# Gated FFN, chunked gated delta-rule mixer, second FFN, final RMS norm

A Trainium2 kernel in Tile, and a series of changes to it. Each change is traced through the code, then its result is given.

The kernel keeps activations channel-major in half-token tiles of `[P, HALF]` and runs its large products as seven-product Strassen-Winograd schemes, each operand split into a `hi` and a `lo` float32r part. Weights arrive by DMA into `raw` tiles, are split into `whi` and `wlo`, and are multiplied by TensorE into PSUM, while a task list runs loads and splits ahead of the matmuls. The mixer builds per-chunk matrices in `build`, inverts the diagonal blocks in `solve`, and scans over eight chunks, with generators interleaving this work with projections and convolutions. Tile assigns slots at first write and generates the semaphores from tracked accesses, and `tc.keep_in_program_order` fixes the order of selected instructions.

## The inputs

The reference program's inputs, by name, type and shape:

~~~text
x: float32 [1, 1024, 1024]
ffn1_norm: float32 [1, 1024]
ffn1_w_in: float32 [1, 1024, 5632]
ffn1_w_out: float32 [1, 2816, 1024]
mix_norm: float32 [1, 1024]
w_mix_in: float32 [1, 1024, 3592]
conv_short_w: float32 [1, 3, 512]
conv_out_norm: float32 [1, 512]
gdn_conv_w: float32 [1, 4, 1536]
gdn_A_log: float32 [1, 4]
gdn_dt_bias: float32 [1, 4]
gdn_out_norm: float32 [1, 128]
w_mix_out: float32 [1, 1024, 1024]
ffn2_norm: float32 [1, 1024]
ffn2_w_in: float32 [1, 1024, 5632]
ffn2_w_out: float32 [1, 2816, 1024]
final_norm: float32 [1024]
~~~

## The kernel

This version passes the check below. Parts that the changes do not touch are left out, as marked.

~~~python
from contextlib import ExitStack
import concourse.bass as bass
import concourse.tile as tile
from concourse import mybir
from concourse._compat import with_exitstack
F32 = mybir.dt.float32
F32R = mybir.dt.float32r
AF = mybir.ActivationFunctionType
ALU = mybir.AluOpType
P = 128
D = 1024
T = 1024
KT = D // P
KH = KT // 2
HALF = 512
NH = T // HALF
FF = 2816
NJ = FF // P
NK = NJ // 2
HEADS = 4
C = 128
NCH = T // C
CPH = NCH // NH
EPS = 1e-6
SLOTS = 56
RAWS = 8
WBUFS = 7
TEMPS = 21
AHEAD_PREP, AHEAD_LOAD = 4, 9
BLK = 32
NB = C // BLK
PACE = (2.7, 2.05)
EARLY = 5
INSIDE = 2
SUM_STEP = 4
C_ID, C_LE, C_GT, C_ONE = 0, 128, 256, 384
C_IND = 512
C_PN = C_IND + 2
C_PP = C_PN + 8
NCONST = C_PP + 8
V_N = {"ffn1": 0, "mix": 8, "ffn2": 16, "final": 24}
V_CS = 32
V_CO = V_CS + 12
V_GC = V_CO + 4
V_AL = V_GC + 48
V_DT = V_AL + 4
V_GN = V_DT + 4
NVEC = V_GN + 1
# ... lines 49 to 67 left out
):
    nc = tc.nc
    PS = bass.MemoryType.PSUM
    const = ctx.enter_context(tc.tile_pool(name="const", bufs=1))
    dram = ctx.enter_context(tc.tile_pool(name="dram", bufs=1, space=bass.MemoryType.DRAM))
    wp = ctx.enter_context(tc.tile_pool(name="wp", bufs=1))
    xp = ctx.enter_context(tc.tile_pool(name="xp", bufs=1))
    def slot(dt, name):
        return xp.tile([P, HALF], dt, name=name, tag="s", bufs=SLOTS)
    def raw_tile(name="raw"):
        return wp.tile([P, HALF], F32, name=name, tag="raw", bufs=RAWS)
    def tt_tile(name):
        return wp.tile([P, HALF], F32, name=name, tag="tt", bufs=4)
    def load(src):
        raw = raw_tile()
        tc.keep_in_program_order(nc.sync.dma_start(out=raw, in_=src))
        return raw
    def split(src, alloc, names=("hi", "lo")):
        hi = alloc(F32R, names[0])
        lo = alloc(F32R, names[1])
        tc.keep_in_program_order(nc.scalar.copy(out=hi, in_=src))
        nc.vector.tensor_tensor(out=lo, in0=src, in1=hi.bitcast(F32), op=ALU.subtract)
        return hi, lo
    def wsplit(src):
        return split(src, lambda dt, name: wp.tile([P, HALF], dt, name=name, tag=name, bufs=WBUFS), ("whi", "wlo"))
    def pool_tt(out, in0, in1, op):
        tc.keep_in_program_order(nc.gpsimd.tensor_tensor(out=out, in0=in0, in1=in1, op=op))
    def dve_tt(out, in0, in1, op):
        nc.vector.tensor_tensor(out=out, in0=in0, in1=in1, op=op)
    tasks, done_to = [], [0, 0, 0]
    def task(run=None, prep=None, load=None):
        tasks.append((load, prep, run))
    def run_tasks(to=None, between=None):
        to = len(tasks) if to is None else to
        while done_to[2] < to:
            stage = 2
            if done_to[1] < min(done_to[2] + AHEAD_PREP + 1, len(tasks)):
                stage = 0 if done_to[0] < min(done_to[1] + AHEAD_LOAD - AHEAD_PREP + 1, len(tasks)) else 1
            f = tasks[done_to[stage]][stage]
            done_to[stage] += 1
            if f is not None:
                f()
            if stage < 2:
                continue
            if between is not None:
                between()
    scope = {}
    def psum(tag="ps"):
        bufs = {"ps": 8, "mm": 4, "aux": 4}[tag]
        return scope["ps"].tile([P, 512], F32, name=f"ps_{tag}", tag=tag, bufs=bufs)
    def temp4(dt, name):
        return scope["temp"](dt, name)
    def temp(dt, name):
        return temp4(dt, name)[:, 3:HALF + 3]
    vs = const.tile([P, NVEC], F32, name="vs")
    nc.scalar.dma_start(out=vs, in_=vec)
    cs = const.tile([P, NCONST], F32, name="cs")
    early = const.tile([P, 1], F32, name="early")
    nc.vector.memset(early, 0.0)
    nc.scalar.activation(out=early, in_=early, func=AF.Square)
    one = const.tile([P, 1], F32, name="one")
    nc.vector.memset(one, 1.0)
    ident = cs[:, C_ID:C_ID + P]
    le = cs[:, C_LE:C_LE + P]
    gt = cs[:, C_GT:C_GT + P]
    ones = cs[:, C_ONE:C_ONE + P]
    ind2 = cs[:, C_IND:C_IND + 2]
    pneg = cs[:, C_PN:C_PN + 8]
    ppn = cs[:, C_PP:C_PP + 8]
    def vcol(i):
        return vs[:, i:i + 1]
    def heads(ap):
        return ap.rearrange("p (h i) -> p h i", h=HEADS)
    def over_heads(ap):
        return ap.unsqueeze(1).broadcast_to([ap.shape[0], HEADS, ap.shape[1]])
    def along(ap, n=P):
        return ap.unsqueeze(2).broadcast_to([P, ap.shape[1], n])
    count, queue = [0], []
    def later(n, f):
        queue.append((count[0] + n, f))
# ... lines 148 to 158 left out
    def prod(ps, w, xs, start):
        for k in range(KH):
            ks = slice(k * P, (k + 1) * P)
            mm3(ps, w[0][:, ks], w[1][:, ks], xs[k][0], xs[k][1], start and k == 0, k == KH - 1)
    class Norm:
        def __init__(self, hh, bank="ps"):
            self.hh, self.acc, self.rb, self.bank, self.waiting = hh, None, None, bank, []
        def square(self, d, eng=None):
            sq = temp(F32, "sq") if self.acc is not None else slot(F32, "nacc")
            nc.scalar.activation(out=sq, in_=self.hh[d], func=AF.Square)
            if self.acc is not None:
                (eng or nc.gpsimd).tensor_tensor(out=self.acc, in0=self.acc, in1=sq, op=ALU.add)
            else:
                self.acc = sq
        def factor(self, total):
            ms = const.tile([P, 4], F32, name="ms", tag="ms", bufs=2)
            nc.vector.tensor_scalar(out=ms, in0=total, scalar1=1.0 / D, scalar2=EPS, op0=ALU.mult, op1=ALU.add)
            self.rs = const.tile([P, 4], F32, name="rs", tag="rs", bufs=4)
            nc.gpsimd.tensor_tensor(out=self.rs, in0=ms, in1=pneg[:, 0:4], op=ALU.pow)
        def reduce(self):
            cp = psum(self.bank)
            for b in range(4):
                tc.keep_in_program_order(
                    nc.tensor.matmul(out=cp[:, b:b + 1], lhsT=self.acc[:, b * P:(b + 1) * P], rhs=ones[:, 0:1],
                                     start=True, stop=True))
            self.factor(cp[:, 0:4])
        def as_they_land(self, idle):
            idle(34)
            for d in range(KT):
                sq = slot(F32, "sq")
                tc.keep_in_program_order(nc.scalar.activation(out=sq, in_=self.hh[d], func=AF.Square))
                if d:
                    nc.vector.tensor_tensor(out=self.acc, in0=self.acc, in1=sq, op=ALU.add)
                else:
                    self.acc = sq
            cp = psum(self.bank)
            for b in range(4):
                tc.keep_in_program_order(
                    nc.tensor.matmul(out=cp[:, b:b + 1], lhsT=self.acc[:, b * P:(b + 1) * P], rhs=one,
                                     start=True, stop=True))
            idle(6)
            self.factor(cp[:, 0:4])
        def row_square(self, i, tile_):
            if i == 0:
                self.tot = const.tile([P, 8], F32, name="tot")
            tc.keep_in_program_order(
                nc.scalar.activation(out=tile_, in_=tile_, func=AF.Square, accum_out=self.tot[:, i:i + 1]))
        def by_rows(self):
            tv = self.tot.rearrange("p (b i) -> p b i", i=2)
            both = const.tile([P, 4], F32, name="both")
            nc.vector.tensor_tensor(out=both, in0=tv[:, :, 0], in1=tv[:, :, 1], op=ALU.add)
            self.factor(both)
        def spread(self, pinned=True):
            self.rb = psum(self.bank)
            for b in range(4):
                tc.keep_in_program_order(
                    nc.tensor.transpose(out=self.rb[:, b * P:(b + 1) * P],
                                        in_=self.rs[:, b:b + 1].broadcast_to([P, P]), identity=ident))
            for f in self.waiting:
                f()
        def after(self, n, m):
            later(n, self.reduce)
            later(n + m, self.spread)
# ... lines 222 to 226 left out
    class Blocks:
        def __init__(self, h, which):
            self.h, self.g = h, V_N[which]
            self.s4, self.pending = [], []
            self.b = {n: [None] * KH for n in ("A11", "A12", "S1", "nS2", "S3", "S4", "A22")}
        def gain(self, d):
            return vcol(self.g + d)
        def norm1(self, rb, d):
            hd_ = self.h[0][d]
            nc.vector.scalar_tensor_tensor(out=hd_, in0=hd_, scalar=self.gain(d), in1=rb,
                                           op0=ALU.mult, op1=ALU.mult)
        def split1(self, d):
            self.b["A11" if d < KH else "A12"][d % KH] = split(self.h[0][d], slot)
# ... lines 240 to 245 left out
        def need(self, k):
            while self.b["S1"][k] is None:
                self.pending.pop(0)()
        def sums(self, part, rb):
            h, b = self.h, self.b
            def first(k):
                s1, s2 = h[1][k], h[0][k]
                nc.vector.tensor_tensor(out=s1, in0=s1, in1=rb, op=ALU.mult)
                nc.vector.tensor_tensor(out=s2, in0=s2, in1=s1, op=ALU.subtract)
                b["S1"][k] = split(s1, slot)
                b["nS2"][k] = split(s2, slot)
            if part == 0:
                self.pending = [lambda k=k: first(k) for k in range(KH)]
                self.need(0)
                for k in range(1, KH):
                    later(SUM_STEP * k, lambda k=k: self.need(k))
            if part == 1:
                for k in range(KH):
                    a22, s2 = h[1][k + KH], h[0][k]
                    nc.vector.scalar_tensor_tensor(out=a22, in0=a22, scalar=self.gain(k + KH), in1=rb,
                                                   op0=ALU.mult, op1=ALU.mult)
                    s4 = temp(F32, "s4")
                    self.s4.append(s4)
                    nc.vector.tensor_tensor(out=s4, in0=h[0][k + KH], in1=s2, op=ALU.add)
                    nc.vector.tensor_tensor(out=s2, in0=s2, in1=a22, op=ALU.add)
                    b["S3"][k] = split(s2, slot)
            if part == 2:
                for k in range(KH):
                    b["A22"][k] = split(h[1][k + KH], slot)
                for k in range(KH):
                    b["S4"][k] = split(self.s4[k], slot)
    class Pair:
        def __init__(self, x, srcs, first, done):
            self.x, self.srcs, self.first, self.done = x, srcs, first, done
            self.r, self.t, self.w, self.pinned, self.tt = {}, {}, {}, False, pool_tt
        def get(self, *names):
            for n in names:
                row, col_ = int(n[1]) - 1, int(n[2]) - 1
                self.r[n] = load(self.srcs[col_][:, row * HALF:(row + 1) * HALF])
        def ready(self, n, src=None):
            self.w[n] = wsplit(self.r[n] if src is None else src)
        def tsum(self, n, p, q, op):
            self.t[n] = tt_tile(n)
            self.tt(self.t[n], p, q, op)
            self.ready(n, self.t[n])
        def run_p1(self):
            self.x_ps = psum()
            prod(self.x_ps, self.w.pop("B11"), self.x.b["A11"], True)
            self.copy_p1()
# ... lines 295 to 299 left out
        def run_p2(self):
            prod(self.x_ps, self.w.pop("B21"), self.x.b["A12"], False)
            self.done("C11", self.first(self.x_ps))
        def head1(self):
            return self.run_p1, lambda: self.ready("B11"), lambda: self.get("B11")
        def head2(self):
            return self.run_p2, lambda: self.ready("B21"), lambda: self.get("B21")
# ... lines 307 to 320 left out
            def inner(a):
                return a[:, 3:HALF + 3]
# ... lines 323 to 331 left out
            def run_p5():
                self.z = psum()
                prod(self.z, self.w.pop("T1"), self.x.b["S1"], True)
# ... lines 335 to 407 left out
    G_BLOCKS = ("A11", "A12", "A22", "S1", "nS2", "S3", "S4")
    def ffn_in(x, norms, w_in, name, start=None):
        gs = {}
        g_dr = {n: [dram.tile([P, HALF], F32, name=f"{name}{n}{k}") for k in range(NK)] for n in G_BLOCKS}
        def put(n, k, g):
            nc.sync.dma_start(out=g_dr[n][k], in_=g)
# ... lines 414 to 442 left out
    def ffn_out(acc, fill, g_dr, w_out, t1_done, t2_done, by_tile=False):
        tsum = {}
        rows = {"B11": (0, 0), "B12": (0, 1), "B21": (1, 0), "B22": (1, 1)}
        def get(n, k):
            row, c = rows[n]
            return load(w_out[2 * k + row][:, c * HALF:(c + 1) * HALF])
        def step(banks, a, b, k, start, held=None):
# ... lines 450 to 455 left out
            def tsums(n, p, q, op):
                tsum[n, k] = slot(F32, n)
                pool_tt(tsum[n, k], p, q, op)
            def ready():
                if b == "B11":
                    tsums("T1", r["B12"], r["B11"], ALU.subtract)
                if b == "B22":
                    tsums("T3", r["B22"], r["B12"], ALU.subtract)
                if b == "nT2":
                    tsums("nT2", tsum["T1", k], r["B22"], ALU.subtract)
                if b == "T4":
                    t = tsum[b, k] = tsum.pop(("nT2", k))
                    pool_tt(t, t, r["B21"], ALU.add)
                ops["x"] = split(r["x"], temp, ("ghi", "glo"))
                ops["w"] = wsplit(tsum[b, k] if b[0] != "B" else r[b])
            def run():
                if start and k == 0:
                    banks[:] = [psum() for _ in range(KH)]
                for d in range(KH):
                    one(d, k == NK - 1)
            def one(d, stop):
                x, w = ops["x"], ops["w"]
                ds = slice(d * P, (d + 1) * P)
# ... lines 479 to 484 left out
        def product(banks, a, b, start, *to, then=None, after=None, by_tile=False):
            held = []
            for k in range(NK):
                step(banks, a, b, k, start, held if by_tile and k >= NK - KH else None)
                if KH <= k < KT:
                    for tile_ in {"A11": ((0, k - KH),), "A12": ((1, k - KH),), "nS2": ((0, k), (1, k))}.get(a, ()):
                        task(lambda tile_=tile_: fill(*tile_))
            def add(ds=range(KH)):
                for d in ds:
                    for n in to:
                        c = acc[0 if n in ("C11", "C12") else 1][d + (KH if n in ("C12", "C22") else 0)]
                        nc.vector.scalar_tensor_tensor(out=c, in0=banks[d], scalar=0.5, in1=c,
                                                       op0=ALU.mult, op1=ALU.add)
                    if then is not None:
                        then(d)
                if after is not None:
                    after()
            if not by_tile:
                task(add)
                return
            for d in range(KH):
                task(lambda d=d: [one(d, i == KH - 1) for i, one in enumerate(held)] and add([d]))
        ba, bb = [], []
        product(ba, "A11", "B11", True, "C11")
        product(bb, "A12", "B21", True, "C11")
        product(ba, "nS2", "nT2", False, "C21")
        product(bb, "S4", "B22", True, "C12")
        product(ba, "S1", "T1", False, "C12", "C22", after=t1_done)
        product(bb, "S3", "T3", True, "C21", "C22", then=lambda d: t2_done(d + KH))
        product(ba, "A22", "T4", True, "C21", then=t2_done, by_tile=by_tile)
    def scoped(stack, name, temps=0):
        scope["sb"] = stack.enter_context(tc.tile_pool(name=name, bufs=1))
        scope["ps"] = stack.enter_context(tc.tile_pool(name=name + "ps", bufs=1, space=PS))
        scope["temp"] = lambda dt, n: scope["sb"].tile([P, HALF + 4], dt, name=n, tag="t", bufs=temps)
    def residual(src):
        tiles = [[None] * KT for _ in range(NH)]
        def fill(hf, d):
            tiles[hf][d] = slot(F32, "h")
            nc.sync.dma_start(out=tiles[hf][d], in_=src[hf][d])
        return tiles, fill
    h = [[slot(F32, "h") for d in range(KT)] for hf in range(NH)]
    h_dr = [[dram.tile([P, HALF], F32, name=f"h_dr{hf}{d}") for d in range(KT)] for hf in range(NH)]
    with ExitStack() as stack:
        scoped(stack, "f1", TEMPS)
        x = Blocks(h, "ffn1")
        norms = [Norm(h[hf]) for hf in range(NH)]
        def get_x(hf, *ds):
            for d in ds:
                tc.keep_in_program_order(nc.sync.dma_start(out=h[hf][d], in_=xT[hf, d]))
        def first_heads(pairs):
            early = pairs[:EARLY]
            four = early[:4]
            for p in early:
                p.pinned = True
            get_x(0, *range(KT))
            tc.keep_in_program_order(nc.sync.dma_start(out=cs, in_=cst))
            for p in four:
                p.get("B11")
            rows2 = []
            for b in range(KH):
                for i in range(2):
                    rows2.append(slot(F32, "xtok"))
                    tc.keep_in_program_order(nc.sync.dma_start(out=rows2[-1], in_=xtok[b][:, i, :]))
            zero = const.tile([P, HALF], mybir.dt.bfloat16, name="zero")
            nc.vector.memset(zero, 0.0)
            idle_ps = psum()
            def idle(n):
                for _ in range(n):
                    tc.keep_in_program_order(
                        nc.tensor.matmul(out=idle_ps, lhsT=zero[:, 0:P], rhs=zero, start=True, stop=True))
            norms[0].as_they_land(idle)
            norms[0].spread()
            idle(5)
            for p in four:
                p.x_ps = psum()
                p.ready("B11")
            def first(k):
                x.norm1(norms[0].rb, k)
                x.split1(k)
                norms[1].row_square(k, rows2[k])
            def run(k):
                for p in four:
                    w, ks = p.w["B11"], slice(k * P, (k + 1) * P)
                    mm3(p.x_ps, w[0][:, ks], w[1][:, ks], *x.b["A11"][k], k == 0, k == KH - 1)
                if k == KH - 1:
                    for p in four:
                        p.w.pop("B11")
                        p.copy_p1()
                    norms[1].spread()
            for k in range(KH):
                first(k)
# ... lines 576 to 609 left out
        rb2 = const.tile([P, HALF], F32, name="rb2")
        nm[1].then(lambda: nc.scalar.copy(out=rb2, in_=nm[1].rb))
        wba2 = const.tile([P, 12, 16], F32R, name="wba2")
        def split_ba():
            wba = const.tile([P, 12, 8], F32, name="wba")
# ... lines 615 to 618 left out
        ba = const.tile([P, NCH, 8], F32, name="ba")
# ... lines 620 to 628 left out
        def finish_ba(hf, bas):
            pt = psum()
            for c in range(CPH):
                nc.tensor.transpose(out=pt[:, c * 16:(c + 1) * 16], in_=bas[0:16, c * C:(c + 1) * C],
                                    identity=ident[0:16, 0:16])
            ptv = pt[:, 0:16 * CPH].rearrange("p (c e) -> p c e", e=16)
            bl = const.tile([P, CPH, 8], F32, name="bl", tag="bl", bufs=1)
            nc.vector.tensor_copy(out=bl, in_=ptv[:, :, 8:16])
            bah = ba[:, hf * CPH:(hf + 1) * CPH, :]
            nc.vector.tensor_tensor(out=bah, in0=ptv[:, :, 0:8], in1=bl, op=ALU.add)
            if hf == 1:
                gates()
        def small(name, n=NCH * HEADS):
            return const.tile([P, n], F32, name=name, tag=name)
        def ch(ap):
            return ap.rearrange("p (c e) -> p c e", e=HEADS)
        ghi, glo = (const.tile([P, NCH * HEADS], F32R, name=n) for n in ("ghi", "glo"))
        mask = const.tile([P, 2 * P], F32R, name="mask")
        tc.keep_in_program_order(nc.vector.tensor_copy(out=mask[:, 0:P], in_=gt))
        tc.keep_in_program_order(nc.vector.tensor_copy(out=mask[:, P:2 * P], in_=ones))
        yfull, x64s = [], []
        for i in range(2):
            yf = const.tile([P, HEADS * P], F32, name=f"yf{i}")
            nc.gpsimd.memset(yf, 0.0)
            yfull.append(yf)
            xs = const.tile([64, HEADS * 64], F32, name=f"x64{i}")
            nc.gpsimd.memset(xs, 0.0)
            x64s.append(xs)
        beta = small("beta")
        gcol = small("gcol")
        def gates():
            nc.scalar.activation(out=ch(beta), in_=ba[:, :, 0:4], func=AF.Exp, scale=-1.0)
            nc.vector.tensor_scalar(out=beta, in0=beta, scalar1=1.0, scalar2=None, op0=ALU.add)
            nc.vector.reciprocal(out=beta, in_=beta)
# ... lines 663 to 690 left out
        qkv_dr = [[dram.tile([CPH, P, HEADS, C], F32, name=f"qkv_dr{g}{hf}") for hf in range(NH)] for g in range(3)]
        v_dr = [dram.tile([P, HALF + 3], F32, name=f"v_dr{n}") for n in range(HEADS)]
        u_dr = [dram.tile([P, HALF + 3], F32, name=f"u_dr{n}") for n in range(12)]
# ... lines 694 to 730 left out
        def get_unit():
            if loaded:
                ahead.append([wsplit(r) for r in loaded.pop(0)])
# ... lines 734 to 739 left out
    z_dr = [dram.tile([P, HEADS, HALF], F32, name=f"z_dr{hf}") for hf in range(NH)]
    y_dr = [[[dram.tile([P, 2, HALF], F32, name=f"y_dr{part}{hf}{pr}") for pr in range(2)]
             for hf in range(NH)] for part in range(2)]
    with ExitStack() as stack:
        scoped(stack, "mx")
        mx = scope["sb"]
        def halo(dt, name):
            return mx.tile([P, HALF + 4], dt, name=name, tag="halo", bufs=5)
# ... lines 748 to 757 left out
        def rings(**counts):
            n = 0
            for name, b in counts.items():
                ring[name] = gd_tiles[n:n + b]
                n += b
        def gt_tile(name, bufs=None):
            if name not in ring:
                return mx.tile([P, HEADS * P], F32, name=name, tag=name, bufs=bufs)
            used[name] = used.get(name, -1) + 1
            return ring[name][used[name] % len(ring[name])]
        def col(name, n=HEADS):
            return mx.tile([P, n], F32, name=name, tag=name, bufs=2)
        def per_head(ps, lhs, rhs, start=True, stop=True):
            for t in range(HEADS):
                sl = slice(t * P, (t + 1) * P)
                nc.tensor.matmul(out=ps[:, sl], lhsT=lhs[:, sl], rhs=rhs[:, sl], start=start, stop=stop)
        def flip(src):
            ps = psum("aux")
            for t in range(HEADS):
                sl = slice(t * P, (t + 1) * P)
                nc.tensor.transpose(out=ps[:, sl], in_=src[:, sl], identity=ident)
            return ps
        def cols(a, c):
            return a[:, c * HEADS:(c + 1) * HEADS]
        def hd(ap):
            return ap.rearrange("p (h i) -> p h i", h=HEADS)
        def small_tile(name, bufs=2):
            return mx.tile([P, HEADS * BLK], F32, name=name, tag=name, bufs=bufs)
        def rows(r, n=BLK):
            return slice(r * BLK, r * BLK + n)
        def blocks(ps, pairs, lhs, rhs):
            for src, dst in pairs:
                for t in range(HEADS):
                    nc.tensor.matmul(out=ps[rows(dst), t * BLK:(t + 1) * BLK], lhsT=lhs(t, src, dst),
                                     rhs=rhs(t, src), start=True, stop=True,
                                     tile_position=(src * BLK, dst * BLK))
        def compact(a):
            return lambda t, r, *_: a[rows(r), t * BLK:(t + 1) * BLK]
        chunk = {}
        per_chunk = {n: small(n) for n in ("bk2", "gl", "qn", "qn2")}
        stash = [{n: dram.tile([P, HEADS * P], F32, name=f"st_{n}{c}") for n in ("kg", "qg", "v", "kd", "at", "lt")}
                 for c in range(NCH)]
        diag_l = [dram.tile([CPH, HEADS, P, BLK], F32, name=f"diag_l{g}") for g in range(NH)]
        diag_x = [dram.tile([CPH, HEADS, P, BLK], F32, name=f"diag_x{g}") for g in range(NH)]
        def keep(c, name, tile_):
            nc.sync.dma_start(out=stash[c][name], in_=tile_)
        def build(c):
            hf, ts = c // CPH, slice((c % CPH) * C, (c % CPH + 1) * C)
            qT, kT, vT = gt_tile("qT"), gt_tile("kT"), gt_tile("vT")
            for g, dst in ((1, kT), (0, qT), (2, vT)):
                nc.sync.dma_start(out=heads(dst), in_=qkv_dr[g][hf][c % CPH])
            r0 = []
            for part in (ghi, glo):
                r = gt_tile("r0")
                nc.gpsimd.tensor_tensor(out=heads(r), in0=over_heads(le), in1=along(cols(part, c).bitcast(F32)),
                                        op=ALU.mult)
                r0.append(r)
            yield
            yield
            ssq = col("ssq", 2 * HEADS)
            pk2 = flip(kT)
            for t in range(HEADS):
                junk = mx.tile([P, P], F32, name="junk", tag="junk", bufs=1)
                nc.scalar.activation(out=junk, in_=pk2[:, t * P:(t + 1) * P], func=AF.Square,
                                     accum_out=ssq[:, t:t + 1])
            bk2 = cols(per_chunk["bk2"], c)
            nc.vector.tensor_scalar(out=bk2, in0=ssq[:, 0:HEADS], scalar1=EPS, scalar2=None, op0=ALU.add)
            nc.vector.reciprocal(out=bk2, in_=bk2)
            nc.vector.tensor_tensor(out=bk2, in0=bk2, in1=cols(beta, c), op=ALU.mult)
            pd = psum("aux")
            for i, r in enumerate(r0):
                nc.tensor.matmul(out=pd, lhsT=mask[:, 0:P], rhs=r, start=(i == 0), stop=(i == 1))
            pe = psum("aux")
            for i, r in enumerate(r0):
                nc.tensor.matmul(out=pe, lhsT=mask[:, P:2 * P], rhs=r, start=(i == 0), stop=(i == 1))
            dec = gt_tile("dec")
            nc.scalar.activation(out=dec, in_=pd, func=AF.Exp)
            eb = gt_tile("eb")
            nc.scalar.activation(out=eb, in_=pe, func=AF.Exp)
            nc.vector.tensor_copy(out=cols(per_chunk["gl"], c), in_=heads(eb)[:, :, C - 1])
            kd = gt_tile("kd")
            nc.vector.tensor_tensor(out=heads(kd), in0=heads(pk2), in1=along(heads(dec)[:, :, C - 1]), op=ALU.mult)
            keep(c, "kd", kd)
            yield
            pk = psum("aux")
            per_head(pk, kT, kT)
            lt = gt_tile("lt")
            for t in range(HEADS):
                sl = slice(t * P, (t + 1) * P)
                nc.vector.scalar_tensor_tensor(out=lt[:, sl], in0=pk[:, sl], scalar=bk2[:, t:t + 1],
                                               in1=dec[:, sl], op0=ALU.mult, op1=ALU.mult)
            keep(c, "lt", lt)
            for r in range(NB):
                nc.sync.dma_start(out=diag_l[hf][c % CPH][:, rows(r), :].rearrange("h p j -> p h j"),
                                  in_=heads(lt)[rows(r), :, rows(r)])
            yield
            pq = psum("aux")
            per_head(pq, kT, qT)
            at = dec
            nc.vector.tensor_tensor(out=at, in0=pq, in1=dec, op=ALU.mult)
            nc.gpsimd.affine_select(out=heads(at), in_=heads(at), pattern=[[0, HEADS], [1, C]], base=0,
                                    channel_multiplier=-1, compare_op=ALU.is_ge, fill=0.0)
            keep(c, "at", at)
            yield
            pq2 = flip(qT)
            for t in range(HEADS):
                junk = mx.tile([P, P], F32, name="junk", tag="junk", bufs=1)
                nc.scalar.activation(out=junk, in_=pq2[:, t * P:(t + 1) * P], func=AF.Square,
                                     accum_out=ssq[:, HEADS + t:HEADS + t + 1])
            nc.vector.tensor_scalar(out=ssq, in0=ssq, scalar1=EPS, scalar2=None, op0=ALU.add)
            nrm = col("nrm", 2 * HEADS)
            nc.gpsimd.tensor_tensor(out=nrm, in0=ssq, in1=ppn, op=ALU.pow)
            nc.gpsimd.tensor_tensor(out=kT, in0=kT, in1=eb, op=ALU.mult)
            keep(c, "kg", kT)
            nc.gpsimd.tensor_tensor(out=qT, in0=qT, in1=eb, op=ALU.mult)
            keep(c, "qg", qT)
            yield
            pv2 = flip(vT)
            v = gt_tile("v")
            nc.vector.tensor_tensor(out=heads(v), in0=heads(pv2), in1=along(nrm[:, 0:HEADS]), op=ALU.mult)
            keep(c, "v", v)
            qn, qn2 = cols(per_chunk["qn"], c), cols(per_chunk["qn2"], c)
            nc.vector.tensor_scalar(out=qn, in0=nrm[:, HEADS:2 * HEADS], scalar1=float(P) ** -0.5, scalar2=None,
                                    op0=ALU.mult)
            nc.vector.scalar_tensor_tensor(out=qn2, in0=qn, scalar=1.0 / P, in1=qn, op0=ALU.mult, op1=ALU.mult)
            yield
        def solve(g):
            nb = CPH * HEADS * NB
            hr = BLK // 2
            lb, xb = [tt_tile(f"lb{i}")[0:nb] for i in range(2)], [tt_tile(f"xb{i}")[0:nb] for i in range(2)]
            for i in range(2):
                half = slice(i * HALF, (i + 1) * HALF)
                nc.sync.dma_start(out=lb[i], in_=diag_l[g].rearrange("c h (r i) j -> (c h r) (i j)", i=BLK)[:, half])
                nc.sync.dma_start(out=xb[i], in_=eye[:, half])
            yield
            for j in range(BLK - 1):
                lrow, xrow = ((t[j // hr][:, j % hr * BLK:(j % hr + 1) * BLK]) for t in (lb, xb))
                for i in range(2):
                    lo, hi = max(j + 1, i * hr), (i + 1) * hr
                    if lo >= hi:
                        continue
                    n = hi - lo
                    tmp = mx.tile([nb, hr * hr], F32, name="sv", tag="sv", bufs=1)
                    tv = tmp[:, 0:n * (j + 1)].rearrange("p (a b) -> p a b", b=j + 1)
                    nc.vector.tensor_tensor(out=tv, in0=lrow[:, lo:hi].unsqueeze(2).broadcast_to([nb, n, j + 1]),
                                            in1=xrow[:, 0:j + 1].unsqueeze(1).broadcast_to([nb, n, j + 1]),
                                            op=ALU.mult)
                    xv = xb[i].rearrange("p (a b) -> p a b", b=BLK)[:, lo - i * hr:hi - i * hr, 0:j + 1]
                    nc.vector.tensor_tensor(out=xv, in0=xv, in1=tv, op=ALU.subtract)
                yield
            for i in range(2):
                half = slice(i * HALF, (i + 1) * HALF)
                nc.sync.dma_start(out=diag_x[g].rearrange("c h (r i) j -> (c h r) (i j)", i=BLK)[:, half], in_=xb[i])
            yield
        def finish(c):
# ... lines 913 to 949 left out
            p64 = mx.tile([P, HEADS * 64], F32, name="p64", tag="p64", bufs=1)
# ... lines 951 to 963 left out
        def scan(c):
# ... lines 965 to 1002 left out
            for t in range(HEADS):
                junk = mx.tile([P, P], F32, name="junk", tag="junk", bufs=1)
# ... lines 1005 to 1022 left out
        def conv_norm(acc, t, hf):
            sq = mx.tile([P, HALF], F32, name="sq", tag="cs", bufs=3)
            nc.scalar.activation(out=sq, in_=acc, func=AF.Square)
            def reduce():
# ... lines 1027 to 1030 left out
                ms = mx.tile([P, 8], F32, name="cms", tag="cms", bufs=2)
                nc.vector.tensor_scalar(out=ms, in0=pc2[:, 0:8], scalar1=1.0 / 64, scalar2=EPS,
                                        op0=ALU.mult, op1=ALU.add)
                rs = mx.tile([P, 8], F32, name="crs", tag="crs", bufs=2)
                nc.gpsimd.tensor_tensor(out=rs, in0=ms, in1=pneg[:, 0:8], op=ALU.pow)
                later(16 if t < 3 else 8, lambda: scale(rs))
            def scale(rs):
                rw = mx.tile([P, HALF], F32, name="rw", tag="cs", bufs=3)
# ... lines 1039 to 1060 left out
        def z_steps():
            for t in range(HEADS):
                def evac(hf, ps):
                    s = mx.tile([P, HALF], F32, name="s", tag="cs", bufs=3)
# ... lines 1065 to 1068 left out
        def conv_steps():
            for t in range(4):
                ccs, us, accs = [], [], []
                def evac_c(hf, ps):
                    cc = mx.tile([P, HALF], F32, name="cc", tag="cs", bufs=3)
                    nc.scalar.copy(out=cc, in_=ps)
                    ccs.append(cc)
                def evac_h(hf, ps):
# ... lines 1077 to 1084 left out
                    acc = mx.tile([P, HALF], F32, name="acc", tag="acc", bufs=3)
# ... lines 1086 to 1090 left out
                def evac_b(hf, ps):
                    nc.vector.tensor_tensor(out=accs[hf], in0=ps, in1=accs[hf], op=ALU.mult)
                    conv_norm(accs[hf], t, hf)
                for evac in (evac_c, evac_h, evac_b):
                    yield from unit_steps(evac)
        def others():
            yield from z_steps()
            yield from conv_steps()
        def late_convs():
            first = [(n, 0, v_dr[n - 8]) for n in (10, 11)]
            for n, hf, src in first + [(n, 1, u_dr[n]) for n in (4, 5, 6, 7, 0, 1, 2, 3, 8, 9, 10, 11)]:
# ... lines 1102 to 1104 left out
                conv4(n, hf, u, mx.tile([P, HALF], F32, name="cv", tag="acc", bufs=3))
# ... lines 1106 to 1109 left out
        def pump(n):
            owed[0] += n
            while owed[0] >= 1:
                owed[0] -= 1
                if next(rest, rest) is rest:
                    tick()
        def pipeline(gens, lag):
            gens, live = list(gens), []
            while gens or live:
                if gens and (not live or live[-1][1] >= lag):
                    live.append([gens.pop(0), 0])
                for e in list(live):
                    if next(e[0], live) is live:
                        live.remove(e)
                    else:
                        e[1] += 1
                        yield
        scanned = set()
        def inverse_and_scan(c):
# ... lines 1129 to 1132 left out
            yield from scan(c)
            scanned.add(c)
        def drive(main, n_main, side, n_side):
            for _ in main:
                pump(n_main)
                for _ in range(n_side):
                    next(side, None)
        def second_half():
            for _ in pipeline([build(c) for c in (6, 7)], 6):
                pump(PACE[1])
                yield
            solving = solve(1)
            for _ in solving:
                next(solving, None)
                yield
        rings(qT=3, kT=3, vT=3, v=2, dec=3, kd=2, lt=2, eb=2)
        for _ in range(4):
            next(late)
        builds = pipeline([build(c) for c in range(CPH)], 3)
        drive(builds, PACE[0], late, 1)
        for _ in late:
            pass
        side = solve(0)
        drive(pipeline([build(c) for c in (4, 5)], 3), PACE[0], side, 3)
        for _ in side:
            pass
        gd_tiles.append(mx.tile([P, HALF], F32, name="gd2"))
        rings(qT=2, kT=2, vT=1, v=1, dec=1, kd=1, lt=1, eb=1, kg=2, qg=2, vs=2, kds=2, at=2, lts=1, zt=1, ot=1)
        side = second_half()
        scans = pipeline([inverse_and_scan(c) for c in range(NCH)], 5)
        next(scans)
        pump(7)
        while CPH - 1 not in scanned:
            next(scans)
            pump(PACE[1])
            next(side, None)
        h2 = [[None] * KT for _ in range(NH)]
        h2_dr = [[dram.tile([P, HALF], F32, name=f"h2_dr{hf}{d}") for d in range(KT)] for hf in range(NH)]
        x2 = Blocks(h2, "ffn2")
        norms2 = [Norm(h2[0], "mm"), Norm(h2[1])]
        def mix_out(part, hf, last, also=None):
            bank = "mm"
            ys, w = [], {}
# ... lines 1176 to 1179 left out
            def ready(u):
                if u == 0:
                    ys[:] = [split(y, slot) for y in ys]
                w[u] = [wsplit(r) for r in w[u]]
                if not last:
                    for d in (2 * u, 2 * u + 1):
                        h2[hf][d] = slot(F32, "h2")
                        tc.keep_in_program_order(nc.scalar.dma_start(out=h2[hf][d], in_=h_dr[hf][d]))
            def run(u, dd):
                d = 2 * u + dd
                ps = psum(bank)
                for k in range(4):
                    wk, sl = w[u][k // 2], slice((k % 2 * 2 + dd) * P, (k % 2 * 2 + dd + 1) * P)
                    mm3(ps, wk[0][:, sl], wk[1][:, sl], *ys[k], k == 0, k == 3)
                hn = h2[hf][d]
                nc.vector.tensor_tensor(out=hn, in0=ps, in1=hn, op=ALU.add)
                if last:
                    norms2[hf].square(d, nc.vector if hf else None)
                    nc.sync.dma_start(out=h2_dr[hf][d], in_=hn)
                    if hf == 1 and d >= KH:
                        x2.begin2(d - KH)
            for u in range(4):
                task(lambda u=u: run(u, 0), lambda u=u: ready(u), lambda u=u: loads(u))
                task(lambda u=u: run(u, 1), also and (lambda u=u: also(u)))
        run_tasks()
        def between():
            for _ in range(2):
                next(scans, None)
        n_first = len(tasks)
        task(lambda: [None for _ in rest])
        mix_out(1, 0, False)
        run_tasks(n_first + 5, between)
        mix_out(0, 0, True)
        task(lambda: norms2[0].after(8, 4))
        norms2[0].then(lambda: [x2.norm1(norms2[0].rb, d) for d in range(KT)])
        mix_out(0, 1, False)
        run_tasks(len(tasks), between)
        for _ in scans:
            pass
        while queue:
            tick()
        mix_out(1, 1, True, lambda u: [x2.split1(d) for d in (2 * u, 2 * u + 1)])
        n_mix = len(tasks)
        task(lambda: norms2[1].after(8, 4))
        g_dr = ffn_in(x2, norms2, w2_in, "f2")
        run_tasks(n_mix)
    with ExitStack() as stack:
        scoped(stack, "f2", TEMPS)
        acc, fill = residual(h2_dr)
        last = [Norm(acc[hf]) for hf in range(NH)]
        def pre_scaled(d):
            return d % 3 == 1
        def gain(hf, d):
            a = acc[hf][d]
            nc.scalar.activation(out=a, in_=a, func=AF.Copy, scale=vcol(V_N["final"] + d))
        def scale_out(hf, cut=slice(0, HALF)):
            rb = temp(F32, "rbs")
            nc.scalar.copy(out=rb[:, cut], in_=last[hf].rb[:, cut])
            for d in range(KT):
                a = acc[hf][d][:, cut]
                if pre_scaled(d):
                    nc.gpsimd.tensor_tensor(out=a, in0=a, in1=rb[:, cut], op=ALU.mult)
                else:
                    nc.vector.scalar_tensor_tensor(out=a, in0=a, scalar=vcol(V_N["final"] + d),
                                                   in1=last[hf].rb[:, cut], op0=ALU.mult, op1=ALU.mult)
                nc.sync.dma_start(out=out[hf, d][:, cut], in_=a)
        def out_t1():
            for d in range(KT):
                last[0].square(d)
            last[0].after(14, 4)
            last[0].then(lambda: [gain(0, d) for d in range(KT) if pre_scaled(d)] and scale_out(0))
        def out_t2(d):
            if d == KH - 1:
                last[1].held = temp(F32, "sq")
                nc.scalar.activation(out=last[1].held, in_=acc[1][d], func=AF.Square)
            else:
                last[1].square(d, nc.vector)
            if pre_scaled(d):
                gain(1, d)
        ffn_out(acc, fill, g_dr, w2_out, out_t1, out_t2, by_tile=True)
        run_tasks()
        sums = [psum() for _ in range(2)]
# ... lines 1262 to 1268 left out
        for i in range(2):
            ms, rs = (const.tile([P, 2], F32, name=f"{n}{i}") for n in ("last_ms", "last_rs"))
# ... lines 1271 to 1297 left out
def kernel(**inputs):
# ... lines 1299 to 1303 left out
    def chan(v):
        return v.reshape(-1, P).T
    def w_in(w):
        w = w.reshape(KT, P, 2, NJ, P).transpose(3, 2, 1, 0, 4)
        return w.reshape(NJ, 2, P, KT * P)
    def col_tiles(w):
        n = w.shape[1] // P
        return w.reshape(KT, P, n, P).transpose(2, 1, 0, 3).reshape(n, P, KT * P)
# ... lines 1312 to 1337 left out
    args = [nc.dram_tensor(k, v.shape, mybir.dt.from_np(v.dtype), kind="ExternalInput").ap()
            for k, v in arrays.items()]
    out = nc.dram_tensor("out_0_dram", (NH, KT, P, HALF), F32, kind="ExternalOutput").ap()
# ... lines 1341 to 1346 left out
~~~

## The check

Each version is built for the chip and then run in the instruction-level simulator with its race detector on. The run must end, and the outputs must be finite and agree with the reference within bounds. A version can fail by a data race (a PSUM bank conflict among them), a semaphore race, a deadlock, NaN or inf, wrong values, a read of memory that it has not written, or a refusal by the build. The simulator fills memory that was never written with NaN and refuses most reads of bytes that still belong to an earlier tile. Tile gives a tile its slot at its first write; tiles of one tag take their slots in the order in which the code first writes them, while other ready work may be reordered; a deadlock over slots is found when the kernel is built.

## Change 1, to the kernel above

~~~diff
--- before.py
+++ after.py
@@ -847,9 +847,10 @@
                 nc.vector.scalar_tensor_tensor(out=lt[:, sl], in0=pk[:, sl], scalar=bk2[:, t:t + 1],
                                                in1=dec[:, sl], op0=ALU.mult, op1=ALU.mult)
             keep(c, "lt", lt)
+            dl = small_tile("dl", 1)
             for r in range(NB):
-                nc.sync.dma_start(out=diag_l[hf][c % CPH][:, rows(r), :].rearrange("h p j -> p h j"),
-                                  in_=heads(lt)[rows(r), :, rows(r)])
+                nc.scalar.copy(out=hd(dl)[rows(r)], in_=heads(lt)[rows(r), :, rows(r)])
+            nc.sync.dma_start(out=diag_l[hf][c % CPH].rearrange("h p j -> p h j"), in_=hd(dl))
             yield
             pq = psum("aux")
             per_head(pq, kT, qT)
~~~

The change has `build` gather the four diagonal blocks of `lt` into a new one-buffer tile `dl` with ScalarE copies, and store them to `diag_l` in one DMA instead of four. Two things are to be checked: whether `dl` holds each block at the partitions and columns that the rearranged `diag_l` store expects, and whether the one slot of `dl` is reused only after the previous chunk's store has read it.

`dl` has `HEADS * BLK` = 128 columns, and `hd(dl)` views them as 4 heads of 32. For each `r` of `NB` = 4, the copy reads partitions 32r to 32r+31 of `lt` and, in every head, columns 32r to 32r+31. It writes the same partitions of `hd(dl)`, head by head, at columns 0 to 31. The view `diag_l[hf][c % CPH].rearrange("h p j -> p h j")` takes element (p, h, j) from partition p, head h, column j, the pairing of the four separate stores. Four copies of 32 partitions fill all 128, so the store reads no unwritten byte.

`small_tile("dl", 1)` gives one slot, and each chunk's tile has five accessors: four ScalarE copies and one sync store. The next chunk's first copy takes the slot only after that store has read it. The store needs its own four copies, and those need this chunk's four writes of `lt`. All of these precede the next chunk's copies in the code, and none reads anything of a later chunk, so the wait points backwards only.

Verdict: it passes the check.

Result: the version passed the check.

## Change 2, on top of change 1

~~~diff
--- before.py
+++ after.py
@@ -644,8 +644,8 @@
             return ap.rearrange("p (c e) -> p c e", e=HEADS)
         ghi, glo = (const.tile([P, NCH * HEADS], F32R, name=n) for n in ("ghi", "glo"))
         mask = const.tile([P, 2 * P], F32R, name="mask")
-        tc.keep_in_program_order(nc.vector.tensor_copy(out=mask[:, 0:P], in_=gt))
-        tc.keep_in_program_order(nc.vector.tensor_copy(out=mask[:, P:2 * P], in_=ones))
+        nc.vector.tensor_copy(out=mask[:, 0:P], in_=gt)
+        nc.vector.tensor_copy(out=mask[:, P:2 * P], in_=ones)
         yfull, x64s = [], []
         for i in range(2):
             yf = const.tile([P, HEADS * P], F32, name=f"yf{i}")
~~~

The change drops `tc.keep_in_program_order` from the two VectorE copies that fill the halves of `mask` from `gt` and `ones`. Two things are to be checked: whether tracked dependencies alone place both copies after the load of `cs` and before every matmul that reads `mask`, and whether the copies, once free to move, leave the slot order and the remaining program-order chain satisfiable.

`gt` is columns 256 to 383 of `cs` and `ones` is columns 384 to 511; both come from the one load `nc.sync.dma_start(out=cs, in_=cst)` in `first_heads`, which the code defines earlier, in the `f1` scope. The two copies read `cs` and write columns 0 to 127 and 128 to 255 of `mask`. `build` reads those halves as `lhsT=mask[:, 0:P]` for `pd` and `lhsT=mask[:, P:2 * P]` for `pe`. Each link is a write followed by a read of a tile, which Tile records with or without a program-order mark. Neither copy can pass the load, and no matmul can pass its copy.

`mask` is the only printed tile of its name in `const`, a pool open for the whole kernel, so whichever copy runs first takes a slot that nothing else contends for. The copies take no other slot. Run early, they wait only for the `cs` load, which follows the eight loads of `get_x(0, *range(KT))` into 8 of 56 slots. These two are the only VectorE instructions that carry the mark, so the marked instructions of the other engines keep their order, and no new wait appears.

Verdict: it passes the check.

Result: the version passed the check.

## Change 3, on top of change 1

~~~diff
--- before.py
+++ after.py
@@ -1243,7 +1243,7 @@
                 else:
                     nc.vector.scalar_tensor_tensor(out=a, in0=a, scalar=vcol(V_N["final"] + d),
                                                    in1=last[hf].rb[:, cut], op0=ALU.mult, op1=ALU.mult)
-                nc.sync.dma_start(out=out[hf, d][:, cut], in_=a)
+                (nc.scalar if hf and pre_scaled(d) else nc.sync).dma_start(out=out[hf, d][:, cut], in_=a)
         def out_t1():
             for d in range(KT):
                 last[0].square(d)
~~~

The change makes `scale_out` issue the output stores of pre-scaled tiles from the ScalarE queue instead of the sync queue when `hf` is not 0. Two things are to be checked: whether each such store waits for the GpSimd multiply that writes its slice of `a`, and whether no ScalarE instruction queued behind a waiting store, such as the copy into `rb`, is needed before that store can start.

`pre_scaled(d)` holds for d = 1, 4 and 7, but `hf` is 0 in the only call, `scale_out(0)`, so no store moves. For these d, `nc.gpsimd.tensor_tensor` writes `a`, and the store reads that same `a`. The dependency belongs to the tile access, so it would follow the store to a new queue. The DMA page of the Trainium skill states that a semaphore wait is made by the issuing sequencer before dispatch, so the ScalarE sequencer would hold a moved store until the multiply has completed. The destinations `out[hf, d][:, cut]` differ for each d.

The multiply reads `rb[:, cut]`, written by `nc.scalar.copy`, and `a`, scaled by `gain` on ScalarE. Both instructions come before the store in the code and in its dependency chain, so they would stand ahead of it on ScalarE. Behind a waiting store could stand the stores of later d. The waiting store reads none of those results, so the queue would be delayed but no circle would form.

Verdict: it passes the check.

Result: the version passed the check.

## Change 4, to the kernel above

~~~diff
--- before.py
+++ after.py
@@ -112,9 +112,14 @@
             if between is not None:
                 between()
     scope = {}
-    def psum(tag="ps"):
-        bufs = {"ps": 8, "mm": 4, "aux": 4}[tag]
-        return scope["ps"].tile([P, 512], F32, name=f"ps_{tag}", tag=tag, bufs=bufs)
+    pp = ctx.enter_context(tc.tile_pool(name="pp", bufs=1, space=PS))
+    turn = [0]
+    def psum(name="ps"):
+        tag = name
+        if name == "ps":
+            tag = "mm" if turn[0] % 8 in (1, 4, 7) else "aux"
+            turn[0] += 1
+        return pp.tile([P, 512], F32, name=f"ps_{name}", tag=tag, bufs={"mm": 3, "aux": 5}[tag])
     def temp4(dt, name):
         return scope["temp"](dt, name)
     def temp(dt, name):
@@ -514,7 +519,6 @@
         product(ba, "A22", "T4", True, "C21", then=t2_done, by_tile=by_tile)
     def scoped(stack, name, temps=0):
         scope["sb"] = stack.enter_context(tc.tile_pool(name=name, bufs=1))
-        scope["ps"] = stack.enter_context(tc.tile_pool(name=name + "ps", bufs=1, space=PS))
         scope["temp"] = lambda dt, n: scope["sb"].tile([P, HALF + 4], dt, name=n, tag="t", bufs=temps)
     def residual(src):
         tiles = [[None] * KT for _ in range(NH)]
@@ -799,6 +803,7 @@
                  for c in range(NCH)]
         diag_l = [dram.tile([CPH, HEADS, P, BLK], F32, name=f"diag_l{g}") for g in range(NH)]
         diag_x = [dram.tile([CPH, HEADS, P, BLK], F32, name=f"diag_x{g}") for g in range(NH)]
+        solvable = set()
         def keep(c, name, tile_):
             nc.sync.dma_start(out=stash[c][name], in_=tile_)
         def build(c):
@@ -809,21 +814,10 @@
             r0 = []
             for part in (ghi, glo):
                 r = gt_tile("r0")
-                nc.gpsimd.tensor_tensor(out=heads(r), in0=over_heads(le), in1=along(cols(part, c).bitcast(F32)),
+                nc.vector.tensor_tensor(out=heads(r), in0=over_heads(le), in1=along(cols(part, c).bitcast(F32)),
                                         op=ALU.mult)
                 r0.append(r)
             yield
-            yield
-            ssq = col("ssq", 2 * HEADS)
-            pk2 = flip(kT)
-            for t in range(HEADS):
-                junk = mx.tile([P, P], F32, name="junk", tag="junk", bufs=1)
-                nc.scalar.activation(out=junk, in_=pk2[:, t * P:(t + 1) * P], func=AF.Square,
-                                     accum_out=ssq[:, t:t + 1])
-            bk2 = cols(per_chunk["bk2"], c)
-            nc.vector.tensor_scalar(out=bk2, in0=ssq[:, 0:HEADS], scalar1=EPS, scalar2=None, op0=ALU.add)
-            nc.vector.reciprocal(out=bk2, in_=bk2)
-            nc.vector.tensor_tensor(out=bk2, in0=bk2, in1=cols(beta, c), op=ALU.mult)
             pd = psum("aux")
             for i, r in enumerate(r0):
                 nc.tensor.matmul(out=pd, lhsT=mask[:, 0:P], rhs=r, start=(i == 0), stop=(i == 1))
@@ -835,6 +829,17 @@
             eb = gt_tile("eb")
             nc.scalar.activation(out=eb, in_=pe, func=AF.Exp)
             nc.vector.tensor_copy(out=cols(per_chunk["gl"], c), in_=heads(eb)[:, :, C - 1])
+            yield
+            ssq = col("ssq", 2 * HEADS)
+            pk2 = flip(kT)
+            for t in range(HEADS):
+                junk = mx.tile([P, P], F32, name="junk", tag="junk", bufs=1)
+                nc.scalar.activation(out=junk, in_=pk2[:, t * P:(t + 1) * P], func=AF.Square,
+                                     accum_out=ssq[:, t:t + 1])
+            bk2 = cols(per_chunk["bk2"], c)
+            nc.vector.tensor_scalar(out=bk2, in0=ssq[:, 0:HEADS], scalar1=EPS, scalar2=None, op0=ALU.add)
+            nc.vector.reciprocal(out=bk2, in_=bk2)
+            nc.vector.tensor_tensor(out=bk2, in0=bk2, in1=cols(beta, c), op=ALU.mult)
             kd = gt_tile("kd")
             nc.vector.tensor_tensor(out=heads(kd), in0=heads(pk2), in1=along(heads(dec)[:, :, C - 1]), op=ALU.mult)
             keep(c, "kd", kd)
@@ -850,6 +855,7 @@
             for r in range(NB):
                 nc.sync.dma_start(out=diag_l[hf][c % CPH][:, rows(r), :].rearrange("h p j -> p h j"),
                                   in_=heads(lt)[rows(r), :, rows(r)])
+            solvable.add(c)
             yield
             pq = psum("aux")
             per_head(pq, kT, qT)
@@ -867,9 +873,9 @@
             nc.vector.tensor_scalar(out=ssq, in0=ssq, scalar1=EPS, scalar2=None, op0=ALU.add)
             nrm = col("nrm", 2 * HEADS)
             nc.gpsimd.tensor_tensor(out=nrm, in0=ssq, in1=ppn, op=ALU.pow)
-            nc.gpsimd.tensor_tensor(out=kT, in0=kT, in1=eb, op=ALU.mult)
+            nc.vector.tensor_tensor(out=kT, in0=kT, in1=eb, op=ALU.mult)
             keep(c, "kg", kT)
-            nc.gpsimd.tensor_tensor(out=qT, in0=qT, in1=eb, op=ALU.mult)
+            nc.vector.tensor_tensor(out=qT, in0=qT, in1=eb, op=ALU.mult)
             keep(c, "qg", qT)
             yield
             pv2 = flip(vT)
@@ -1146,14 +1152,18 @@
                 next(solving, None)
                 yield
         rings(qT=3, kT=3, vT=3, v=2, dec=3, kd=2, lt=2, eb=2)
-        for _ in range(4):
+        for _ in range(6):
             next(late)
-        builds = pipeline([build(c) for c in range(CPH)], 3)
-        drive(builds, PACE[0], late, 1)
-        for _ in late:
-            pass
-        side = solve(0)
-        drive(pipeline([build(c) for c in (4, 5)], 3), PACE[0], side, 3)
+        def beside_builds():
+            yield from late
+            while CPH - 1 not in solvable:
+                yield
+            solving = solve(0)
+            for _ in solving:
+                next(solving, None)
+                yield
+        side = beside_builds()
+        drive(pipeline([build(c) for c in range(CPH + 2)], 3), PACE[0], side, 1)
         for _ in side:
             pass
         gd_tiles.append(mx.tile([P, HALF], F32, name="gd2"))
@@ -1203,7 +1213,7 @@
                 task(lambda u=u: run(u, 1), also and (lambda u=u: also(u)))
         run_tasks()
         def between():
-            for _ in range(2):
+            for _ in range(1 if NCH - 2 in scanned else 2):
                 next(scans, None)
         n_first = len(tasks)
         task(lambda: [None for _ in rest])
~~~

The change serves all PSUM tiles from one pool with three `mm` and five `aux` slots, reorders `build`, moves some GpSimd products to VectorE, and runs `late` and `solve(0)` beside six pipelined builds. Two things are to be checked: whether `late` writes the second half of `qkv_dr` before `build(4)` loads it, and whether each `ps` tile's assigned tag can free a slot while `ba` or `bb` is held.

Before `build(4)` is first stepped, the pipeline at lag 3 has yielded 25 times, so with the 6 direct calls `late` has been advanced up to 31 times for its 14 units. That place concerns values read at run time; slots are settled sooner, when the kernel is built.

`psum()` gives `mm` to turns 1, 4 and 7 of each eight, so any eight consecutive turns hold three `mm` and five `aux`. In `ffn_out`, product 1 takes four turns for `ba`, product 2 four for `bb`, and product 4 four more for `bb`, in the phases `ba` had. If `ba` took two `mm`, held until product 5's `add`, the new `bb` needs two and finds one. If `ba` took one, the new `bb` needs three `aux` and finds two.

Product 4's `run` uses one `ops["w"]` for all four banks, so no step returns its `whi` while a bank is missing. `WBUFS` is 7 and `NK` is 11: steps 0 to 6 hold every slot, step 7's split waits, and product 5's splits follow it. `ba` is never released.

Verdict: it deadlocks.

Result: the version deadlocked.

~~~text
DeadlockException: Deadlock detected!
Tile whi_5056 (needed by I-5058, InstTensorCopy from kernel.py::88) is waiting for a slot of tag 'whi' (without tag= or offset=, a tile's tag is its name) of pool 'wp' (bufs=7); all of that tag's slots are held by whi_4874, whi_4902, whi_4930, whi_4958, whi_4978, whi_5010, whi_5032.
Tile ps_ps_4985 (needed by I-4995, InstMatmult from kernel.py::160) is waiting for a slot of tag 'mm' of pool 'pp' (bufs=3); all of that tag's slots are held by ps_ps_4043, ps_ps_4045, ps_ps_4983.
Tile raw_5072 (needed by I-5073, InstDMACopy from kernel.py::83) is waiting for a slot of tag 'raw' (without tag= or offset=, a tile's tag is its name) of pool 'wp' (bufs=8); all of that tag's slots are held by raw_4920, raw_4946, raw_4948, raw_4966, raw_4968, raw_4998, raw_5000, raw_5048.
[cut]
~~~

## Change 5, on top of change 2

~~~diff
--- before.py
+++ after.py
@@ -25,7 +25,7 @@
 SLOTS = 56
 RAWS = 8
 WBUFS = 7
-TEMPS = 21
+TEMPS = 20
 AHEAD_PREP, AHEAD_LOAD = 4, 9
 BLK = 32
 NB = C // BLK
@@ -182,21 +182,18 @@
                     nc.tensor.matmul(out=cp[:, b:b + 1], lhsT=self.acc[:, b * P:(b + 1) * P], rhs=ones[:, 0:1],
                                      start=True, stop=True))
             self.factor(cp[:, 0:4])
-        def as_they_land(self, idle):
-            idle(34)
-            for d in range(KT):
-                sq = slot(F32, "sq")
-                tc.keep_in_program_order(nc.scalar.activation(out=sq, in_=self.hh[d], func=AF.Square))
-                if d:
-                    nc.vector.tensor_tensor(out=self.acc, in0=self.acc, in1=sq, op=ALU.add)
-                else:
-                    self.acc = sq
+        def as_they_land(self):
             cp = psum(self.bank)
-            for b in range(4):
-                tc.keep_in_program_order(
-                    nc.tensor.matmul(out=cp[:, b:b + 1], lhsT=self.acc[:, b * P:(b + 1) * P], rhs=one,
-                                     start=True, stop=True))
-            idle(6)
+            for j in range(KH):
+                two = [slot(F32, "sq") for _ in range(2)]
+                for i, sq in enumerate(two):
+                    tc.keep_in_program_order(
+                        nc.scalar.activation(out=sq, in_=self.hh[2 * j + i], func=AF.Square))
+                nc.vector.tensor_tensor(out=two[0], in0=two[0], in1=two[1], op=ALU.add)
+                for b in range(4):
+                    tc.keep_in_program_order(
+                        nc.tensor.matmul(out=cp[:, b:b + 1], lhsT=two[0][:, b * P:(b + 1) * P], rhs=one,
+                                         start=(j == 0 and b == 0), stop=(j == KH - 1), skip_group_check=True))
             self.factor(cp[:, 0:4])
         def row_square(self, i, tile_):
             if i == 0:
@@ -264,9 +261,9 @@
                     a22, s2 = h[1][k + KH], h[0][k]
                     nc.vector.scalar_tensor_tensor(out=a22, in0=a22, scalar=self.gain(k + KH), in1=rb,
                                                    op0=ALU.mult, op1=ALU.mult)
-                    s4 = temp(F32, "s4")
+                    s4 = h[0][k + KH]
                     self.s4.append(s4)
-                    nc.vector.tensor_tensor(out=s4, in0=h[0][k + KH], in1=s2, op=ALU.add)
+                    nc.vector.tensor_tensor(out=s4, in0=s4, in1=s2, op=ALU.add)
                     nc.vector.tensor_tensor(out=s2, in0=s2, in1=a22, op=ALU.add)
                     b["S3"][k] = split(s2, slot)
             if part == 2:
@@ -545,16 +542,8 @@
                 for i in range(2):
                     rows2.append(slot(F32, "xtok"))
                     tc.keep_in_program_order(nc.sync.dma_start(out=rows2[-1], in_=xtok[b][:, i, :]))
-            zero = const.tile([P, HALF], mybir.dt.bfloat16, name="zero")
-            nc.vector.memset(zero, 0.0)
-            idle_ps = psum()
-            def idle(n):
-                for _ in range(n):
-                    tc.keep_in_program_order(
-                        nc.tensor.matmul(out=idle_ps, lhsT=zero[:, 0:P], rhs=zero, start=True, stop=True))
-            norms[0].as_they_land(idle)
+            norms[0].as_they_land()
             norms[0].spread()
-            idle(5)
             for p in four:
                 p.x_ps = psum()
                 p.ready("B11")
@@ -1243,7 +1232,7 @@
                 else:
                     nc.vector.scalar_tensor_tensor(out=a, in0=a, scalar=vcol(V_N["final"] + d),
                                                    in1=last[hf].rb[:, cut], op0=ALU.mult, op1=ALU.mult)
-                nc.sync.dma_start(out=out[hf, d][:, cut], in_=a)
+                (nc.scalar if hf and pre_scaled(d) else nc.sync).dma_start(out=out[hf, d][:, cut], in_=a)
         def out_t1():
             for d in range(KT):
                 last[0].square(d)
~~~

The change sums squares pairwise and accumulates them in `cp`, removes the idle matmuls, builds `s4` in place and cuts `TEMPS` to 20. Two things are to be checked: whether one `start` in `cp` makes all four columns begin afresh and then accumulate, and whether `SLOTS` suffices with `h[0][k + KH]` held until `S4` is split.

`cp` is one `[P, 512]` F32 tile, a whole 2 KiB bank. Only the matmul at `j == 0 and b == 0` carries `start`, and it writes 128 partitions. The PSUM page of the Trainium skill states that such a matmul clears the written bits of the bank on all quadrants it writes, and that later ones overwrite clear elements and add to set ones. The 16 matmuls are kept in order, so columns 1 to 3 begin afresh and all four accumulate.

Seven blocks of four `hi`/`lo` pairs make 56 tiles, and `SLOTS` is 56. Entering part 2, five blocks hold 40 slots, `h[1][4..7]` and `h[0][4..7]` eight more: 48. `A22` takes 8 and frees 4: 52. Each `S4` split takes two and frees one: 53, 54, 55. For k = 3, `hi` takes the 56th. `lo` needs a 57th, while `h[0][7]` is released only by the subtract that writes `lo`. The other 55 are block halves, which every pair multiplies again, as `run_p1` does `A11`, and `S4` is itself one of the factors.

Verdict: it deadlocks.

Result: the version deadlocked.

~~~text
DeadlockException: Deadlock detected!
Tile lo_845 (needed by I-847, InstTensorTensor from kernel.py::89) is waiting for a slot of tag 's' of pool 'xp' (bufs=56); all of that tag's slots are held by h_81, hi_289, hi_296, hi_302, hi_308, hi_366, hi_372, hi_378, hi_384, hi_502, hi_506, hi_529, hi_533, hi_557, hi_561, hi_589, hi_593, hi_706, hi_713, hi_720, hi_727, hi_816, hi_820, hi_824, hi_828, hi_832, hi_836, hi_840, hi_844, lo_290, lo_297, lo_303, lo_309, lo_367, lo_373, lo_379, lo_385, lo_503, lo_507, lo_530, lo_534, lo_558, lo_562, lo_590, lo_594, lo_707, lo_714, lo_721, lo_728, lo_817, lo_821, lo_825, lo_829, lo_833, lo_837, lo [cut]
If the tiles on a line above must be live at the same time, raise bufs= for their tag or give some of them another tag.
  line 1331, in kernel: with _tile.TileContext(nc) as tc:
~~~
